# A change to a kernel

A Trainium2 kernel in raw Bass. Each change is traced through the code before it is run; then its result is given, and at the end why.

## The inputs

From the reference program:

~~~python
D_MODEL = 2048
BATCH = 1
SEQ = 512
DEPTH = 1
DEC_BATCH = 8
DEC_SEQ = 1
PAST_LEN = 4096
PAGE_SIZE = 128
D_HG = D_MODEL // 2
D_NSA = D_MODEL - D_HG
HG_DK = 128
HG_DV = 128
HG_HEADS = D_HG // HG_DK
HG_CHUNK = 32
NSA_DH = 64
NSA_HEADS = D_NSA // NSA_DH
NSA_KV_HEADS = 4
NSA_GROUP = NSA_HEADS // NSA_KV_HEADS
KV_DIM = NSA_KV_HEADS * NSA_DH
CMP_L = 32
CMP_D = 16
CMP_R = CMP_L // CMP_D
CMP_HID = 2 * NSA_DH
SLC_L = 64
N_SEL = 16
WINDOW = 512
SLC_QBLK = 16
WIN_QBLK = 128
D_IN = 4 * D_HG + 2 * D_NSA + 6 * KV_DIM + 3 * NSA_HEADS
ALPHA = (2.0 * DEPTH) ** 0.25
BETA = (8.0 * DEPTH) ** -0.25
LN_EPS = 1e-5
RMS_EPS = 1e-6
FORCED_SCORE = 1e4
kernel_name = 'hymba_hgrn2_nsa_decode_step'
_drawn_inputs = setup_inputs
def setup_inputs(seed: int = 0) -> dict:
    key = jax.random.key(seed)
    ks = jax.random.split(key, 16)
    nrm = jax.random.normal
    f32 = jnp.float32
    n_pages = PAST_LEN // PAGE_SIZE
    n_pool = (DEC_BATCH * n_pages * 5) // 4
    win_buf = min(WINDOW, PAST_LEN)
    x_prompt = nrm(ks[0], (BATCH, SEQ, D_MODEL), f32)
    x_sample = nrm(ks[1], (DEC_BATCH, DEC_SEQ, D_MODEL), f32)
    cache_kv = nrm(ks[2], (DEPTH, n_pool, PAGE_SIZE, 4, NSA_KV_HEADS, NSA_DH), f32)
    cache_win = nrm(ks[3], (DEPTH, DEC_BATCH, win_buf, 2, NSA_KV_HEADS, NSA_DH), f32)
    state_hgrn = 0.5 * nrm(ks[4], (DEPTH, DEC_BATCH, HG_HEADS, HG_DK, HG_DV), f32)
    page_table = jax.random.permutation(ks[5], n_pool)[:DEC_BATCH * n_pages].reshape(DEC_BATCH, n_pages).astype(jnp.int32)
    w_in = nrm(ks[6], (DEPTH, D_MODEL, D_IN), f32) * D_MODEL ** -0.5
    hg_lb = nrm(ks[7], (DEPTH + 1, D_HG), f32)
    hg_norm_g = 1.0 + 0.02 * nrm(ks[8], (DEPTH, D_HG), f32)
    cmp_w1 = nrm(ks[9], (DEPTH, 2, CMP_L, NSA_DH, CMP_HID), f32) * (CMP_L * NSA_DH) ** -0.5
    cmp_w2 = nrm(ks[10], (DEPTH, 2, CMP_HID, NSA_DH), f32) * CMP_HID ** -0.5
    cmp_pe = 0.5 * nrm(ks[11], (DEPTH, 2, CMP_L, NSA_DH), f32)
    w_out = nrm(ks[12], (DEPTH, D_MODEL, D_MODEL), f32) * (BETA * D_MODEL ** -0.5)
    ln_g = 1.0 + 0.02 * nrm(ks[13], (DEPTH, D_MODEL), f32)
    ln_b = 0.02 * nrm(ks[14], (DEPTH, D_MODEL), f32)
    return {'x_prompt': x_prompt, 'x_sample': x_sample, 'cache_kv': cache_kv, 'cache_win': cache_win,
            'state_hgrn': state_hgrn, 'page_table': page_table, 'w_in': w_in, 'hg_lb': hg_lb,
            'hg_norm_g': hg_norm_g, 'cmp_w1': cmp_w1, 'cmp_w2': cmp_w2, 'cmp_pe': cmp_pe,
            'w_out': w_out, 'ln_g': ln_g, 'ln_b': ln_b}
def setup_inputs(seed=0):
    import zlib
    import numpy as np
    out = dict(_drawn_inputs(seed))
    spreads = {}
    factors = {'cache_kv': 7.487, 'hg_norm_g': 8.0, 'ln_g': 2.755, 'ln_b': 2.788}
    for name, (base, spread) in spreads.items():
        noise = np.random.default_rng([zlib.crc32(name.encode()), seed]).standard_normal(out[name].shape)
        drawn = base * np.exp(spread * noise) if base else spread * noise
        out[name] = jnp.asarray(drawn.astype(out[name].dtype))
    for name, factor in factors.items():
        out[name] = (out[name] * factor).astype(out[name].dtype)
    return out
~~~

## The kernel

This version passes the check below. Parts that the changes do not touch are left out, as marked.

~~~python
from contextlib import ExitStack
import numpy as np
import concourse.bass as bass
from concourse import mybir
F32 = mybir.dt.float32
I32 = mybir.dt.int32
U32 = mybir.dt.uint32
ALU = mybir.AluOpType
ACT = mybir.ActivationFunctionType
AX_X = mybir.AxisListType.X
P = 128
D = 2048
KT = D // P
SEQ = 512
NB = 8
T = SEQ + NB
TH = T // 2
NQT = SEQ // P
HG = 8
KVH, G, DH = 4, 4, 64
CL, CD = 32, 16
# ... lines 22 to 26 left out
PSUB = SEQ // CD
PCMP = PSUB - 1
NBLK = PAST // SL
WIN = 512
LEVELS = (64, 32, 16, 8, 4, 2, 1)
NLEV = len(LEVELS) + 1
SCALE = DH ** -0.5
# ... lines 34 to 41 left out
C_ID, C_ONE, C_CAUS = 0, 128, 256
# ... lines 43 to 49 left out
C_EPS = C_OWN + 256
# ... lines 51 to 92 left out
    def sem(name):
        made.append(nc.alloc_semaphore(prefix + name))
        return made[-1]
    ctx.callback(release)
    return sem
class Leads:
    def __init__(self, *sems):
        self.sems = sems
    def give(self, eng):
        for s in self.sems:
            eng.sem_inc(s, 1)
    def after(self, eng, s, n):
        eng.wait_ge(s, n + any(s is x for x in self.sems))
def hgrn_phase(nc, io, keep):
    const, masks, oT = keep["const"], keep["masks"], keep["oT"]
    cst = lambda a, n: const[:, a:a + n]
    ident, ones = cst(C_ID, P), cst(C_ONE, P)
    with ExitStack() as ctx:
        sb = lambda name, shape, dt=F32: ctx.enter_context(nc.sbuf_tensor(name, shape, dt))
        ps = lambda name, shape: ctx.enter_context(nc.psum_tensor(name, shape, F32))
        sem = _semaphores(nc, ctx)
# ... lines 114 to 119 left out
        hp = sb("hp", [P, 4])
# ... lines 121 to 125 left out
        X = [sb(f"X{L}", [P, SEQ]) for L in LEVELS]
# ... lines 127 to 137 left out
        x_in, par_in = sem("x_in"), sem("par_in")
# ... lines 139 to 147 left out
        kd_t, kd_e, ds = sem("kd_t"), sem("kd_e"), sem("ds")
# ... lines 149 to 153 left out
        leads = Leads(st, o_e, lnm, fk, fin, at, st_out, new_out)
        after = leads.after
        block = ctx.enter_context(nc.Block())
        @block.gpsimd
        def _(pool):
            leads.give(pool)
        @block.sync
        def _(sp):
# ... lines 162 to 166 left out
            for a in range(4):
                sp.dma_start(xT[:, 4 * a:4 * a + 4], io["xT"][:, 4 * a:4 * a + 4]).then_inc(x_in, 16)
            sp.dma_start(w[1], io["w_in"][1]).then_inc(w_in[1], 16)
            def load(h, js):
                for j in js:
                    after(sp, proj, 4 * h + j - 1)
                    sp.dma_start(w[j % 2], io["w_in"][bass.ds(4 * h + j, 1)]
                                 .rearrange("a p k e -> p (a k) e")).then_inc(w_in[j % 2], 16)
            def states(h, last):
                after(sp, st, 4 * h + 4)
                sp.dma_start(io["hgrn_prompt"][bass.ds(h, 1)].rearrange("a k v -> k (a v)"),
                             St[:, 3, :]).then_inc(st_out, 16)
                after(sp, snew, h + 1)
                sp.dma_start(io["hgrn_sample"][:, bass.ds(h, 1)].rearrange("b a k v -> k (b a) v"),
# ... lines 181 to 183 left out
            def load_state(h):
                sp.dma_start(Sold[:], io["state"][:, bass.ds(h, 1)]
# ... lines 186 to 196 left out
        def _(pe):
# ... lines 198 to 209 left out
            def turn_values(h):
# ... lines 211 to 213 left out
                for c in range(NQT):
                    mm = nc.tensor.transpose(pM[:, c, :], hi[:, c * P:(c + 1) * P], ident)
                mm.then_inc(v_t, 1)
                after(pe, fk, h + 1)
                nc.tensor.transpose(pO[0:NB, 0:P], kT[:, SEQ:T], ident)
                nc.tensor.transpose(pO[0:NB, P:2 * P], hi[:, SEQ:T], ident).then_inc(s_t, 1)
            def turn_decayed(h):
                after(pe, kd_r, h + 1)
                after(pe, v_e, h + 1)
                for c in range(NQT):
                    mm = nc.tensor.transpose(pM[:, c, :], kd[:, c * P:(c + 1) * P], ident)
# ... lines 225 to 231 left out
            def state_terms(h):
# ... lines 233 to 235 left out
                mm.then_inc(ds, 1)
            def levels(h, c):
# ... lines 238 to 243 left out
                cols = slice(c * P, (c + 1) * P)
                for n in range(NLEV):
                    left, right = (X[n], X[n]) if n < 7 else (kT, hq)
                    mm = nc.tensor.matmul(lev[:, n, :], left[:, cols], right[:, cols], start=True, stop=True)
                mm.then_inc(lv, 1)
            def outputs(h):
                after(pe, s_e, h + 1)
                for c in range(NQT):
                    cols = slice(c * P, (c + 1) * P)
# ... lines 253 to 270 left out
            after(pe, x_in, 64)
# ... lines 272 to 301 left out
        def _(act):
            def empty(h, j, free=None):
# ... lines 304 to 306 left out
                nc.scalar.activation(raw[j][:].rearrange("p (a t) -> p a t", a=2), pj[j % 2][:, :, 0:TH],
                                     ACT.Copy).then_inc(evac, 1)
            def first(h):
                after(act, evac, 4 * h + 1)
                after(act, fk, h)
                nc.scalar.activation(en[:], hf[:], ACT.Sigmoid)
                nc.scalar.activation(ep[:], hf[:], ACT.Sigmoid, scale=-1.0).then_inc(exps, 1)
                after(act, evac, 4 * h + 4)
                after(act, fin, h)
                nc.scalar.activation(gg[:], hg[:], ACT.Sigmoid).then_inc(eg, 1)
# ... lines 317 to 321 left out
                for n in range(7):
                    after(act, dlev, 7 * h + n + 1)
                    nc.scalar.activation(X[n][:], X[n][:], ACT.Exp).then_inc(elev, 1)
            def values(h):
                after(act, v_t, h + 1)
                nc.scalar.activation(Vn[:], pM[:], ACT.Copy).then_inc(v_e, 1)
            def decayed(h):
                after(act, kd_t, h + 1)
                nc.scalar.activation(kdn[:], pM[:], ACT.Copy).then_inc(kd_e, 1)
            def norm(h):
                after(act, ms, h + 1)
                nc.scalar.activation(rs[:, 0:SEQ].rearrange("p (a b) -> p a b", a=4), lev[:, 0:4, :], ACT.Ln,
                                     scale=1.0 / P, bias=const[:, C_EPS:C_EPS + 1]).then_inc(lnm, 1)
                nc.scalar.activation(rs[:, SEQ:T], lev[:, 4, 0:NB], ACT.Ln,
                                     scale=1.0 / P, bias=const[:, C_EPS:C_EPS + 1]).then_inc(lnm, 1)
# ... lines 337 to 357 left out
        def _(v):
# ... lines 359 to 375 left out
            def gates(h):
                nc.vector.tensor_copy(hp[:, 0:2].unsqueeze(2), lbx[:, 3:5, bass.ds(h, 1)])
                nc.vector.tensor_copy(hp[:, 2:3], normg[:, bass.ds(h, 1)]).then_inc(hp_ready, 1)
# ... lines 379 to 389 left out
                for n, L in enumerate(LEVELS):
                    a, x = halves(A[:], L), halves(X[n][:], L)
# ... lines 392 to 394 left out
            def decays(h):
# ... lines 396 to 400 left out
                for n, L in enumerate(LEVELS):
                    after(v, elev, 7 * h + n + 1)
                    x = halves(X[n][:], L)
# ... lines 404 to 420 left out
            def prompt_states(h):
                after(v, ds, h + 1)
# ... lines 423 to 436 left out
            def finish(h):
# ... lines 438 to 449 left out
                nc.vector.tensor_tensor(oT[:, bass.ds(h, 1), :].rearrange("p a t -> p (a t)"), osb[:], gg[:],
# ... lines 451 to 459 left out
def projection_phase(nc, io, keep):
    xT, w, hN = keep["xT"], keep["w"], keep["hN"]
    with ExitStack() as ctx:
        sem = _semaphores(nc, ctx)
# ... lines 464 to 467 left out
        leads = Leads(*evac)
        after = leads.after
# ... lines 470 to 472 left out
        def _(pool):
            leads.give(pool)
        def filled(n, i):
            return (hN[:, bass.ds(2 * i + n, 1), :].rearrange("p s (a t) -> p (s a) t", a=2), pj[n][:, :, 0:TH])
        @block.sync
        def _(sp):
            def load(n, i):
                sp.dma_start(w[n], io["w_in"][bass.ds(4 * HG + 2 * i + n, 1)]
# ... lines 481 to 504 left out
        def _(act):
            with act.Fori(0, pairs + 1) as i:
                after(act, proj, 2 * i + 1)
                nc.scalar.activation(*filled(0, i), ACT.Copy).then_inc(evac[0], 1)
# ... lines 509 to 513 left out
class Chain:
    def __init__(self, eng, sem, i, n, plain=None):
        self.eng, self.sem, self.start, self.n, self.k, self.plain = eng, sem, i * n, n, 0, plain
    def __call__(self, instruction, before_plain=False):
        instruction.then_inc(self.sem, 1)
        self.k += 1
        self.eng.wait_ge(self.sem, self.start + self.k)
        if before_plain:
            self.plain(self.eng)
    def end(self):
        assert self.k == self.n, self.k
def rows_phase(nc, io, keep):
    const, hN, NV, gN, gS = (keep[n] for n in ("const", "hN", "NV", "gN", "gS"))
    w1, w2p, w2v, hb = keep["w1"], keep["w2p"], keep["w2v"], keep["hb"]
    kcT, vc = keep["kcT_p"], keep["vc_p"]
    ident = const[:, C_ID:C_ID + P]
    with ExitStack() as ctx:
        sb = lambda name, shape, dt=F32: ctx.enter_context(nc.sbuf_tensor(name, shape, dt))
        ps = lambda name, shape: ctx.enter_context(nc.psum_tensor(name, shape, F32))
        sem = _semaphores(nc, ctx)
        kvn = sb("kv_new", [NB, 6 * KVH * DH])
        pe_in = sb("pe_in", [P, 2, CL // 2])
        XT = keep["xT"][:].rearrange("p k t -> p (k t)")[:, NQT * 1536:NQT * 1536 + 2 * KVH * CD // 2 * PSUB]
        XT = XT.rearrange("p (a h j n) -> p a h j n", a=2, h=KVH, j=CD // 2)
        sg = sb("sg_p", [P, 2, KVH, PCMP])
        hs = sb("hs_p", [P, 2, KVH, PCMP])
# ... lines 540 to 542 left out
        pH = ps("pH", [P, 2, KVH, 32])
# ... lines 544 to 547 left out
        bias, bias_r = sem("bias"), sem("bias_r")
        gsig, gmul, bg_t = sem("gsig"), sem("gmul"), sem("bg_t")
        xc, hid, hsig, hs_r, kct, kv_r = (sem(n) for n in ("xc", "hid", "hsig", "hs_r", "kct", "kv_r"))
# ... lines 551 to 553 left out
        def _(sp):
            sp.dma_start(pe_in[:], io["pe"]).then_inc(par_in, 16)
            sp.dma_start(w1[:], io["w1"]).then_inc(par_in, 16)
# ... lines 557 to 567 left out
        def _(pe):
            for n, (c, g) in enumerate(groups):
                if n >= 2:
                    pe.wait_ge(copied, n - 1)
                cols, m = (slice(c * P, (c + 1) * P), P) if c < NQT else (slice(SEQ, T), NB)
                for s in range(4):
                    mm = nc.tensor.transpose(tb[n % 2][0:m, s * P:(s + 1) * P], hN[:, KV0 + 4 * g + s, cols], ident)
                mm.then_inc(turned, 1)
            for c in range(NQT):
                mm = nc.tensor.transpose(pK[:, c * P:(c + 1) * P], hN[:, BG0, c * P:(c + 1) * P], ident)
            mm.then_inc(bg_t, 1)
            pe.wait_ge(par_in, 48)
            for kind in range(2):
                for n in range(CL // 2):
                    mm = nc.tensor.matmul(pB[:, kind:kind + 1], w1[:, kind, n, :], pe_in[:, kind, n:n + 1],
                                          start=(n == 0), stop=(n == CL // 2 - 1))
            mm.then_inc(bias, 1)
            pe.wait_ge(xc, 4 * KVH)
            for kind in range(2):
                for n in range(CL // 2):
                    r, jp = divmod(n, CD // 2)
                    mm = nc.tensor.matmul(pH[:, kind, :, 0:PCMP], w1[:, kind, n, :],
                                          XT[:, kind, :, jp, r:r + PCMP],
                                          start=(n == 0), stop=(n == CL // 2 - 1))
            mm.then_inc(hid, 1)
            pe.wait_ge(hs_r, 2)
            pe.wait_ge(w2s, 2)
            pe.wait_ge(gated, 1)
            for hp in range(2):
                for par in range(2):
                    nc.tensor.matmul(pK[:, hp * 32:hp * 32 + PCMP], w2p[:, par, :], hs[:, 0, 2 * hp + par, :],
                                     start=(par == 0), stop=(par == 1))
            for h in range(KVH):
                mm = nc.tensor.matmul(pK[0:PCMP, 64 + h * DH:64 + (h + 1) * DH], hs[:, 1, h, :], w2v[:, 1, :],
# ... lines 602 to 604 left out
        def _(act):
            act.wait_ge(bg_t, 1)
            nc.scalar.activation(gN[:].rearrange("p c n -> p (c n)"), pK[:], ACT.Sigmoid).then_inc(gated, 1)
            for n in range(3):
                nc.scalar.activation(gS[0:16, n, :], hN[32 * n:32 * n + 16, BG0, SEQ:T], ACT.Sigmoid)
            for n in range(NG // 2):
                if n:
                    act.wait_ge(gmul, n)
                nc.scalar.activation(gx[:], hN[:, NG0 + 2 * n:NG0 + 2 * n + 2, :], ACT.Sigmoid).then_inc(gsig, 1)
            act.wait_ge(hid, 1)
            act.wait_ge(bias_r, 1)
            for kind in range(2):
                nc.scalar.activation(sg[:, kind], pH[:, kind, :, 0:PCMP], ACT.Sigmoid,
                                     bias=hb[:, kind:kind + 1]).then_inc(hsig, 1)
        @block.gpsimd
        def _(pool):
            for n in range(2 * KVH):
                par = n % 2
                rows = (hN[par * DH:(par + 1) * DH, KV0 + n // 2, 0:SEQ]
                        .rearrange("p (n j a) -> p a j n", j=CD // 2, a=2))
                for a in range(2):
                    nc.gpsimd.tensor_copy(XT[a * DH:(a + 1) * DH, n // KVH, n % KVH], rows[:, a]).then_inc(xc, 1)
# ... lines 627 to 633 left out
        def _(v):
            for n, (c, g) in enumerate(groups):
                v.wait_ge(turned, n + 1)
                dst, m = (NV[:, c, :], P) if c < NQT else (kvn[:], NB)
                nc.vector.tensor_copy(dst[:, g * 512:(g + 1) * 512], tb[n % 2][0:m, :]).then_inc(copied, 1)
            v.wait_ge(bias, 1)
            nc.vector.tensor_copy(hb[:], pB[:, 0:2]).then_inc(bias_r, 1)
# ... lines 641 to 645 left out
            for kind in range(2):
                v.wait_ge(hsig, 2)
                nc.vector.scalar_tensor_tensor(hs[:, kind], pH[:, kind, :, 0:PCMP], hb[:, kind:kind + 1],
                                               sg[:, kind], ALU.add, ALU.mult).then_inc(hs_r, 1)
# ... lines 650 to 655 left out
def prompt_phase(nc, io, keep):
    const, hN, NV, gN, oT = (keep[n] for n in ("const", "hN", "NV", "gN", "oT"))
    kcT, vc = keep["kcT_p"], keep["vc_p"]
    ident = const[:, C_ID:C_ID + P]
    NU = 2 * NQT
    with ExitStack() as ctx:
        sb = lambda name, shape, dt=F32: ctx.enter_context(nc.sbuf_tensor(name, shape, dt))
        ps = lambda name, shape: ctx.enter_context(nc.psum_tensor(name, shape, F32))
        sem = _semaphores(nc, ctx)
# ... lines 665 to 681 left out
        S = {n: sem("p_" + n) for n in names.split()}
        (q_r, k_r, c_s, c_add, c_max, c_sub, c_exp, c_mul, c_sum, c_top, c_rd, ct, ct_e, s_p, m_d, m_x, nm_r, p_e,
         pt, pe_a, pe_v, pv, rd_a, rd_b, a0, a1, a2, on, ot, fin, cn, cn1) = S.values()
        leads = Leads(*S.values())
        after = leads.after
# ... lines 687 to 690 left out
        def _(pool):
            leads.give(pool)
            with pool.Fori(0, 2) as hp:
                after(pool, pv, hp * 4 * NU)
                for n in range(2):
                    nc.gpsimd.tensor_copy(Kf[:, n, :], hN[:, bass.ds(hp + KV0 + 4 * n + 4, 1), 0:SEQ]
                                          .rearrange("p a t -> p (a t)"))
                nc.gpsimd.tensor_copy(kcf[:], kcT[:, bass.ds(hp, 1), :].rearrange("p a t -> p (a t)"))
                with pool.Fori(0, G) as g:
                    i = hp * G + g
                    after(pool, s_p, i * NU)
                    nc.gpsimd.tensor_copy(Q[:], hN[:, bass.ds(i, 1), 0:SEQ].rearrange("p a t -> p (a t)")
                                          ).then_inc(q_r, 1)
        @block.tensor
        def _(pe):
            def scores(i, u):
                par, qt = divmod(u, NQT)
                rows, cols, n = slice(par * DH, (par + 1) * DH), slice(qt * P, (qt + 1) * P), width(u)
                after(pe, p_e, i * NU + max(u - 1, 0))
                for br in range(2):
                    mm = nc.tensor.matmul(pS[u % 2][:, br, 0:n], Q[rows, cols], Kf[rows, br, 0:n],
                                          start=True, stop=True)
                mm.then_inc(s_p, 1)
            def turn(i, u):
# ... lines 715 to 720 left out
                for br in range(2):
                    for c in range(width(u) // P):
                        mm = nc.tensor.transpose(pT[:, br, c, :], Pb[u % 2][:, br, c * P:(c + 1) * P], ident)
                mm.then_inc(pt, 1)
            def values(i, hp, u):
# ... lines 726 to 729 left out
                for br, kind in ((0, 3), (1, 5)):
                    k = width(u) // P
                    for c in range(k):
                        nc.tensor.matmul(pC[:, 256 + DH * br:256 + DH * br + DH], PT[u % 2][:, br, c, :],
                                         NV[:, c, bass.ds(hp * P + (kind * 256 + par * DH), DH)],
                                         start=(c == 0), stop=(c == k - 1))
                nc.tensor.matmul(pC[:, 256 + 2 * DH:256 + 3 * DH], PTc[0:PCMP, u, :],
                                 vc[0:PCMP, bass.ds(hp * P + par * DH, DH)],
                                 start=True, stop=True).then_inc(pv, 1)
            def step(hp, g):
# ... lines 740 to 744 left out
                for u in range(NU):
                    par, qt = divmod(u, NQT)
                    rows, cols = slice(par * DH, (par + 1) * DH), slice(qt * P, (qt + 1) * P)
                    bank = pC if par == 0 else pX[:].rearrange("p q n -> p (q n)")
                    mm = nc.tensor.matmul(bank[:, 32 * qt:32 * qt + PCMP], Q[rows, cols], kcf[rows, :],
# ... lines 750 to 756 left out
                for u in range(NU):
                    par, qt = divmod(u, NQT)
                    mm = nc.tensor.transpose(pT[0:PCMP, par, qt, :], cs[:, par, qt, 0:PCMP], ident)
# ... lines 760 to 768 left out
                for qt in range(NQT):
                    mm = nc.tensor.transpose(pX[:, qt, :], oN[:, qt].rearrange("p a d -> p (a d)"), ident)
# ... lines 771 to 775 left out
        def _(act):
            def exps(i, u):
# ... lines 778 to 781 left out
                for br in range(2):
                    ins = nc.scalar.activation(Pb[u % 2][:, br, 0:n], pS[u % 2][:, br, 0:n], ACT.Exp,
                                               bias=nm[u % 2][:, br:br + 1], scale=SCALE,
                                               accum_out=den[:, u, br:br + 1])
                ins.then_inc(p_e, 1)
            def empty(i, u):
# ... lines 788 to 790 left out
                nc.scalar.activation(PT[u % 2][:, 0, 0:n, :], pT[:, 0, 0:n, :], ACT.Copy).then_inc(pe_a, 1)
# ... lines 792 to 803 left out
        def _(v):
# ... lines 805 to 820 left out
            def compressed_scores(i):
# ... lines 822 to 825 left out
                for par in range(2):
                    ins = nc.vector.tensor_tensor(s[:, par, :, 0:PCMP],
# ... lines 828 to 830 left out
                ins.then_inc(c_add, 1)
# ... lines 832 to 836 left out
            def compressed_weights(i):
                after(v, c_exp, i + 1)
                for par in range(2):
                    ins = nc.vector.tensor_tensor(cs[:, par], cs[:, par], cm, ALU.mult)
                ins.then_inc(c_mul, 1)
# ... lines 842 to 854 left out
            def combine(i, head0, u):
# ... lines 856 to 863 left out
                nc.vector.tensor_tensor(rd[:, 2:3], crd[:, par, qt:qt + 1], gate[:, 0, bass.ds(head, 1)], ALU.mult)
                nc.vector.tensor_tensor(rd[:, 0:2].unsqueeze(2), rd[:, 0:2].unsqueeze(2),
                                        gate[:, 1:3, bass.ds(head, 1)], ALU.mult).then_inc(rd_b, 1)
# ... lines 867 to 878 left out
            def step(hp, g):
# ... lines 880 to 890 left out
                        top(i, u + 2)
                    if u + 1 < NU:
                        empty(i, u + 1)
                    combine(i, 2 * hp * G + g, u)
                after(v, ot, i + 1)
                nc.vector.tensor_tensor(oT[:, bass.ds(i + HG, 1), 0:SEQ].rearrange("p a t -> p (a t)"),
                                        pX[:].rearrange("p q t -> p (q t)"),
                                        hN[:, bass.ds(i + NG0, 1), 0:SEQ].rearrange("p a t -> p (a t)"),
                                        ALU.mult).then_inc(fin, 1)
            with v.Fori(0, 2) as hp:
                with v.Fori(0, G) as g:
                    step(hp, g)
def decode_phase(nc, io, keep):
    const, oT, gS, qS, ngS = (keep[n] for n in ("const", "oT", "gS", "qS", "ngS"))
    w1, w2p, w2v, hb = (keep[n] for n in ("w1", "w2p", "w2v", "hb"))
    R = KVH * G
    NSLC = (NSEL - 1) * SL + 1
# ... lines 908 to 921 stand in the diff
        Kg, Vg = sb("Kg", [P, NT, KVH, DH]), sb("Vg", [P, NT, KVH, DH])
        Wt = sb("Wt", [P, WIN // P, 2 * KVH * DH])
        KgT = sb("KgT", [P, 2, NT * P])
        KwT = KgT[:, :, 0:WIN]
        qbd = sb("qbd", [P, 2, R])
        pg, pw, pn = sb("pg", [R, NT * P]), sb("pw", [R, WIN]), sb("pn", [R, 260])
        pc = pw[:, 0:256]
        PTc, PTg, PTw = sb("PTcd", [P, 2, R]), sb("PTg", [P, NT, R]), sb("PTw", [P, WIN // P, R])
        col = sb("col", [R, 16])
        acc, om = sb("acc", [R, KVH * DH]), sb("om", [R, KVH * DH])
        ohs = sb("ohs", [P, 2, G])
        i4, i16 = sb("i4", [R, NBLK]), sb("i16", [R, NBLK])
        sc, sc2 = sb("sc", [KVH, NBLK]), sb("sc2", [KVH, NBLK])
        top8, idx8 = sb("top8", [KVH, NSEL]), sb("idx8", [KVH, NSEL], U32)
        idxf, base = sb("idxf", [KVH, NSEL]), sb("base", [KVH, NSEL])
        rb = sb("rb", [KVH, NB, NBLK])
        rhs = sb("rhs", [KVH, 2, KVH, NT])
        gi = sb("gi", [P, 2 * KVH * NT], I32)
        pages = sb("pages", [KVH, NB * NPAGE], I32)
        tb = [ps(f"dtb{n}", [P, 512]) for n in range(2)]
        pH = [ps(f"dpH{n}", [P, 512]) for n in range(2)]
        pK, pO = ps("dpK", [P, 512]), ps("dpO", [P, 512])
# ... lines 944 to 951 stand in the diff
        ct, cev = [sem("ct0"), sem("ct1")], [sem("cev0"), sem("cev1")]
        hid, sgm, hs_r = ([sem(f"{n}{b}") for b in range(2)] for n in ("hid", "sgm", "hs"))
        k2, k2_e = sem("k2"), sem("k2_e")
        init, bchain, cchain, rb_r = (sem(n) for n in ("init", "bchain", "cchain", "rb_r"))
        q_r, cs, nm_c, e_c, pn_r, ptc, ptc_e, pv_c, acc_r = (
            sem(n) for n in ("q_r", "cs", "nm_c", "e_c", "pn_r", "ptc", "ptc_e", "pv_c", "acc_r"))
        imp_r, imp, rhs_r, ix, gi_r = (sem(n) for n in ("imp_r", "imp", "rhs_r", "ix", "gi_r"))
# ... lines 959 to 965 stand in the diff
        def plain(eng):
            eng.sem_inc(passed, 1)
        def steps(eng, do, at_c):
            def step(b, first=False, last=False):
                for item in ORDER:
                    if item == "C":
                        if not first:
                            at_c(b - 1)
                    else:
                        do(item, b, last)
            step(0, first=True)
            with eng.Fori(1, NB - 1) as b:
                step(b)
            step(NB - 1, last=True)
            at_c(NB - 1)
        def following(g, b, last):
            return (g + 1, b) if g < 3 else None if last else (0, b + 1)
        @block.sync
        def _(sp):
# ... lines 985 to 1001 stand in the diff
                plain(sp)
                win = lambda a, n: io["win"][bass.ds(b, 1), 1 + 4 * a:1 + 4 * (a + n)].rearrange(
                    "a (p t) e -> p (a t) e", p=n)
                new = lambda a, n: io["new_rows"][bass.ds(b, 1), a:a + n]
                sp.dma_start(Wt[0:112], win(0, 112)).then_inc(w_in, 16)
                sp.dma_start(Wt[112:127], win(112, 15)).then_inc(w_in, 16)
                sp.dma_start(Wt[127:128, 0:3], io["win"][bass.ds(b, 1), 509:512]).then_inc(w_in, 16)
                sp.dma_start(Wt[127:128, 3], new(1024, 512)).then_inc(w_in, 16)
                for t, a in ((Kg, 512), (Vg, 768)):
                    sp.dma_start(t[SL:SL + 1, NT - 1].rearrange("p h d -> p (h d)"), new(a, 256)).then_inc(new_in, 16)
                sp.wait_ge(w_in, 64 * b + 64)
                plain(sp)
                sp.dma_start(io["win_sample"][bass.ds(b, 1)].rearrange("a (p t) e -> p (a t) e", p=P),
                             Wt[:]).then_inc(w_out, 16)
            rows(0)
            with sp.Fori(1, NB) as b:
                rows(b)
                window(b - 1)
            window(NB - 1)
            after(sp, w_out, 16 * NB)
        @block.gpsimd
        def _(pool):
            leads.give(pool)
            table = cache.rearrange("g r (s d) -> (g r s) d", d=DH)
# ... lines 1026 to 1032 stand in the diff
                plain(pool)
                for kind, tile in enumerate((Kg, Vg)):
                    for h in range(KVH):
                        for t in range(NT):
                            n = P if t < NT - 1 else SL
                            a = (kind * KVH + h) * NT + t
                            pool.indirect_dma_start(
                                out=tile[0:n, t, h, :], out_offset=None, in_=table,
                                in_offset=bass.IndirectOffsetOnAxis(ap=gi[0:n, a:a + 1], axis=0),
                            ).then_inc(g_in, 16)
# ... lines 1043 to 1070 stand in the diff
                        mm.then_inc(hid[g % 2], 1)
                    if n % 2 == 0 and then:
                        turn(*then, n // 2)
                if g == 3:
                    for n in range(2):
                        after(pe, ev[n], 16 * b + (16 if last else 20))
            def second(g, b):
# ... lines 1078 to 1084 stand in the diff
                                                  hs[g % 2][:, 2 * hp + par, :], start=(par == 0), stop=(par == 1))
                else:
                    for h in range(KVH):
                        mm = nc.tensor.matmul(pK[:, h * DH:(h + 1) * DH], hs[g % 2][:, h, :], w2v[:, 1, :],
                                              start=True, stop=True)
                mm.then_inc(k2, 1)
            def scores(out, keys, n, a=0):
                for hp in range(2):
                    mm = nc.tensor.matmul(out[0:R, a:a + n], qbd[:, hp, :], keys[:, hp, a:a + n],
                                          start=(hp == 0), stop=(hp == 1))
                return mm
            def chosen(b):
                pe.wait_ge(g_in, 1024 * b + 1024)
                pe.wait_ge(new_in, 32 * b + 32)
                units = [(Kg, hp, tq) for hp in range(2) for tq in range(2)] + [(Wt, hp, 0) for hp in range(2)]
                for u, (src, hp, tq) in enumerate(units):
                    if u >= 2:
                        pe.wait_ge(cev[u % 2], 3 * b + u // 2)
# ... lines 1103 to 1107 left out
                    for j in range(4):
                        t = 4 * tq + j
                        n = SL + 1 if src is Kg and t == NT - 1 else P
                        rows = (Kg[0:n, t, 2 * hp:2 * hp + 2, :].rearrange("p h d -> p (h d)") if src is Kg
                                else Wt[:, t, hp * P:(hp + 1) * P])
                        mm = nc.tensor.transpose(tb[u % 2][:, j * P:j * P + n], rows, ident[0:n, 0:n])
# ... lines 1114 to 1119 left out
                for t in range(NT):
                    n = min(P, NSLC - t * P)
                    mm = nc.tensor.transpose(tb[0][0:n, t * R:(t + 1) * R], pg[:, t * P:t * P + n], ident[0:R, 0:R])
                mm.then_inc(pts, 1)
                pe.wait_ge(pts_e, b + 1)
                after(pe, acc_r, b + 1)
# ... lines 1126 to 1130 left out
                after(pe, e_w, b + 1)
                plain(pe)
                for t in range(WIN // P):
                    mm = nc.tensor.transpose(tb[1][:, t * R:(t + 1) * R], pw[:, t * P:(t + 1) * P], ident[0:R, 0:R])
# ... lines 1135 to 1142 left out
                for hp in range(2):
                    mm = nc.tensor.transpose(tb[0][:, hp * R:(hp + 1) * R], om[:, hp * P:(hp + 1) * P],
                                             ident[0:R, 0:R])
                mm.then_inc(omt, 1)
                after(pe, c_done, b + 1)
            def blocks(b):
                after(pe, k2_e, 4 * b + 4)
# ... lines 1150 to 1153 left out
                for nt in range(2):
                    n = min(P, NCMP - nt * P)
                    mm = nc.tensor.transpose(tb[0][0:n, nt * R:(nt + 1) * R], pn[:, 1 + nt * P:1 + nt * P + n],
                                             ident[0:R, 0:R])
# ... lines 1158 to 1161 left out
                                 start=True, stop=True).then_inc(imp, 1)
                pe.wait_ge(ptc_e, b + 1)
                for nt in range(2):
                    n = min(P, NCMP - nt * P)
                    mm = nc.tensor.matmul(pO[0:R, 0:256], PTc[0:n, nt, :], vc[0:n, nt, :],
                                          start=(nt == 0), stop=(nt == 1))
                mm.then_inc(pv_c, 1)
                pe.wait_ge(rhs_r, b + 1)
                plain(pe)
                for a in range(2):
                    mm = nc.tensor.matmul(pK[:, 128:128 + KVH * NT], const[0:KVH, C_HALF + a * P:C_HALF + (a + 1) * P],
                                          rhs[:, a].rearrange("p h t -> p (h t)"), start=(a == 0), stop=(a == 1))
                mm.then_inc(ix, 1)
                after(pe, gi_r, b + 1)
            def do(item, b, last):
                if item == "B":
                    blocks(b)
                elif item[0] == "H":
# ... lines 1180 to 1192 stand in the diff
                src = tb[n][:].rearrange("p (s q) -> p q s", q=CD // ROWS)
                a = j % 2
                for par in range(2):
                    dst = XT[g % 2][a * DH:(a + 1) * DH, j // 2:CD // 2:2, 2 * hp + par, 0:HSUB]
# ... lines 1197 to 1209 stand in the diff
            for u in range(n, 6, 2):
                dst, hp, tq = units[u]
                eng.wait_ge(ct[n], 3 * b + u // 2 + 1)
                if u >= 4:
                    eng.wait_ge(ss, b + 1)
                m = 512 if u >= 4 or tq == 0 else NSLC - 512
                dst = dst[:, hp, tq * 512:tq * 512 + m]
                if n == 0:
                    nc.vector.tensor_copy(dst, tb[0][:, 0:m]).then_inc(cev[0], 1)
                else:
                    nc.scalar.activation(dst, tb[1][:, 0:m], ACT.Copy).then_inc(cev[1], 1)
        @block.scalar
        def _(act):
            def sigmoid(g, b):
# ... lines 1224 to 1230 stand in the diff
                nc.scalar.activation(pg[:, 0:NSLC], pS[0:R, 0:NSLC], ACT.Exp, bias=col[:, 4:5], scale=SCALE,
                                     accum_out=col[:, 5:6]).then_inc(e_s, 1)
                act.wait_ge(nm_w, b + 1)
                nc.scalar.activation(pw[:], pS[0:R, 0:WIN], ACT.Exp, bias=col[:, 8:9], scale=SCALE,
                                     accum_out=col[:, 9:10]).then_inc(e_w, 1)
            def do(item, b, last):
                if item[0] == "H":
                    g = int(item[1])
                    then = following(g, b, last)
# ... lines 1240 to 1253 stand in the diff
            V = nc.vector
# ... lines 1255 to 1266 stand in the diff
                    V.tensor_copy(vc[:, half, :], pK[:, 0:KVH * DH]).then_inc(k2_e, 1)
            def queries(b):
                for hp in range(2):
                    for par in range(2):
                        rows = slice(par * DH, (par + 1) * DH)
                        a = hp * 2 * G + par * G
                        ins = V.tensor_copy(qbd[rows, hp, a:a + G].unsqueeze(2),
                                            qS[rows, hp * G:(hp + 1) * G, bass.ds(b, 1)])
                ins.then_inc(q_r, 1)
            def chosen(b):
                c = Chain(v, cchain, b, 10)
                empty_chosen(V, b)
                v.wait_ge(ss, b + 1)
                c(V.tensor_reduce(col[:, 3:4], pS[0:R, 0:NSLC], AX_X, ALU.max))
                V.tensor_scalar(col[:, 4:5], col[:, 3:4], -SCALE, None, ALU.mult).then_inc(nm_s, 1)
                v.wait_ge(sw, b + 1)
                c(V.tensor_reduce(col[:, 7:8], pS[0:R, 0:WIN], AX_X, ALU.max))
# ... lines 1284 to 1290 left out
                after(v, e_w, b + 1)
                c(V.reciprocal(col[:, 5:6], col[:, 5:6]))
                c(V.reciprocal(col[:, 9:10], col[:, 9:10]))
                c(V.tensor_tensor(col[:, 5:6], col[:, 5:6], gS[:, 1, bass.ds(b, 1)], ALU.mult))
                c(V.tensor_tensor(col[:, 9:10], col[:, 9:10], gS[:, 2, bass.ds(b, 1)], ALU.mult))
# ... lines 1296 to 1306 left out
                V.tensor_tensor(oT[:, HG:2 * HG, bass.ds(b + SEQ, 1)], ohs[:].rearrange("p a g -> p (a g)").unsqueeze(2),
                                ngS[:, :, bass.ds(b, 1)], ALU.mult).then_inc(c_done, 1)
            def blocks(b):
# ... lines 1310 to 1334 left out
                c(V.tensor_tensor(oh, oh, rb[:, bass.ds(b, 1), :].to_broadcast([KVH, NSEL, NBLK]), ALU.mult))
                c(V.tensor_reduce(base[:], oh, AX_X, ALU.add))
                for a in range(2):
                    half = base[:].rearrange("p (t a) -> p a t", a=2)[:, a:a + 1, :]
                    ins = V.tensor_tensor(rhs[:, a], half.to_broadcast([KVH, KVH, NT]),
                                          const[0:KVH, C_EXP:C_EXP + 32].rearrange("p (h t) -> p h t", t=NT),
                                          ALU.mult)
                ins.then_inc(rhs_r, 1)
                v.wait_ge(pv_c, b + 1)
                V.tensor_scalar(acc[:], pO[0:R, 0:256], gS[:, 0, bass.ds(b, 1)], None, ALU.mult).then_inc(acc_r, 1)
                v.wait_ge(ix, b + 1)
                V.tensor_tensor(gi[:].rearrange("p (a n) -> p a n", a=2),
                                pK[:, 128:128 + KVH * NT].unsqueeze(1).to_broadcast([P, 2, KVH * NT]),
                                const[:, C_ROW:C_ROW + 64].rearrange("p (a n) -> p a n", a=2),
                                ALU.add).then_inc(gi_r, 1)
                c.end()
            def do(item, b, last):
                g = int(item[1]) if len(item) > 1 else None
                if item[0] == "H":
                    then = following(g, b, last)
# ... lines 1355 to 1369 stand in the diff
                                      ALU.mult, ALU.add)
# ... lines 1371 to 1377 stand in the diff
    NC = D // 512
    tiles = [(t * P, P) for t in range(NQT)] + [(SEQ, NB)]
    with ExitStack() as ctx:
        sb = lambda name, shape, dt=F32: ctx.enter_context(nc.sbuf_tensor(name, shape, dt))
        sem = _semaphores(nc, ctx, "o_")
        w = [sb(f"wo{n}", [P, KT, 512]) for n in range(2)]
        z = [sb(f"z{n}", [P, D]) for n in range(len(tiles))]
        gb = sb("gb", [P, 2, D])
        st = sb("stat", [P, len(tiles), 4])
        junk = sb("junk", [P, 512])
        bank = [ctx.enter_context(nc.psum_tensor(f"py{n}", [P, 512], F32)) for n in range(8)]
        w_in = [sem("w_in0"), sem("w_in1")]
        x_in, gb_in, y_out = sem("x_in"), sem("gb_in"), sem("y_out")
        mm_r, add_r = sem("mm"), sem("add")
        s0, s1, s2, s3, s4, s5, s6, s7 = (sem(f"s{n}") for n in range(8))
        nt = len(tiles)
        block = ctx.enter_context(nc.Block())
        @block.sync
        def _(sp):
            def load(c):
                sp.dma_start(w[c % 2][:], io["w_out"][c]).then_inc(w_in[c % 2], 16)
            load(0)
            for n, (t0, m) in enumerate(tiles):
                sp.dma_start(z[n][0:m], io["x"][t0:t0 + m]).then_inc(x_in, 16)
# ... lines 1402 to 1423 left out
        def _(act):
            for n, (t0, m) in enumerate(tiles):
# ... lines 1426 to 1429 left out
                for c in range(NC):
                    ins = nc.scalar.activation(sq[c][0:m, :], z[n][0:m, c * 512:(c + 1) * 512], ACT.Square,
                                               accum_out=st[0:m, n, c:c + 1])
                ins.then_inc(s3, 1)
                act.wait_ge(s4, n + 1)
                nc.scalar.activation(st[0:m, n, 1:2], st[0:m, n, 0:1], ACT.Ln, scale=1.0 / D,
                                     bias=const[0:m, C_EPS + 1:C_EPS + 2]).then_inc(s5, 1)
# ... lines 1437 to 1439 left out
        def _(v):
            v.wait_ge(x_in, 16 * nt)
            v.wait_ge(gb_in, 16)
            V = nc.vector
# ... lines 1444 to 1471 left out
def build(nc, io):
    with ExitStack() as ctx:
        def tile(stack, name, shape):
            keep[name] = stack.enter_context(nc.sbuf_tensor(name, shape, F32))
# ... lines 1476 to 1482 left out
        tile(ctx, "w1", [P, 2, CL // 2, 2 * DH])
        tile(ctx, "w2v", [P, 2, DH])
        tile(ctx, "w2p", [P, 2, P])
        tile(ctx, "hb", [P, 2])
# ... lines 1487 to 1515 left out
def kernel(x_prompt, x_sample, cache_kv, cache_win, state_hgrn, page_table, w_in, hg_lb, hg_norm_g,
           cmp_w1, cmp_w2, cmp_pe, w_out, ln_g, ln_b):
# ... lines 1518 to 1525 left out
    rows = np.concatenate([np.arange(HG * P)] + [HG * P + o for o in own])
    wo = f(w_out)[0][rows].reshape(KT, P, 4, 512).transpose(2, 1, 0, 3)
    arrays = {
# ... lines 1529 to 1536 left out
        "cache": f(cache_kv)[0].reshape(-1, PAGE, 4 * KVH * DH),
        "win": f(cache_win)[0].reshape(NB, WIN, 2 * KVH * DH),
        "pages": f(page_table).reshape(1, NB * NPAGE),
        "w1": f(cmp_w1)[0].reshape(2, CL // 2, 2 * DH, 2 * DH).transpose(2, 0, 1, 3),
        "w2": f(cmp_w2)[0].transpose(1, 0, 2),
        "pe": f(cmp_pe)[0].reshape(2, CL // 2, 2 * DH).transpose(2, 0, 1),
        "w_out": wo,
# ... lines 1544 to 1564 left out
~~~

## The check

Each version is built for the chip and then run in the instruction-level simulator with its race detector on. The run must end, and the outputs must be finite and agree with the reference within bounds. A version can fail by a data race, a semaphore race, a deadlock, NaN or inf, wrong values, a read of memory that it has not written, or a refusal by the build. The simulator fills memory that was never written with NaN and refuses most reads of bytes that still belong to an earlier tile. The race detector takes semaphore waits and drains, with what follows from them, as order. Queue order serves between TensorE's matmuls and transposes, except in the row-tile case below; on another engine it does not order a compute instruction's write after an earlier compute instruction's read, whatever the distance. It also counts as data races, when nothing orders them, two engines on one PSUM bank and 32-partition quadrant, reads included; two matmuls from different row tiles of one tiling mode into one bank and quadrant; and two Pool instructions in which different Q7 cores both read or both write the same 16 partitions, the cores being counted from each operand's start partition. A wait on an engine's compute instruction covers its earlier compute instructions. Most reads of SBUF or PSUM bytes last written under another tensor's name are refused, padding included.

## Change 1, to the kernel above

~~~diff
--- before.py
+++ after.py
@@ -908,14 +908,14 @@
     NT = NSEL // 2
     HSUB, ROWS, NTILE = NSUB // 2, 4, NPAGE // 8
     SPAN = PAGE // ROWS
-    half_of = lambda g: 1 - g % 2
+    half_of = lambda g: 1 - g // 2
     ident = const[:, C_ID:C_ID + P]
     cache = io["cache"]
     with ExitStack() as ctx:
         sb = lambda name, shape, dt=F32: ctx.enter_context(nc.sbuf_tensor(name, shape, dt))
         ps = lambda name, shape: ctx.enter_context(nc.psum_tensor(name, shape, F32))
         sem = _semaphores(nc, ctx, "d_")
-        X = [[sb(f"X{k}{half}", [P, NTILE, ROWS, KVH * DH]) for half in range(2)] for k in range(2)]
+        X = [sb(f"Xp{half}", [P, NTILE, ROWS, 2 * KVH * DH]) for half in range(2)]
         XT = [sb(f"XT{n}", [P, CD // 2, KVH, HSUB + 1]) for n in range(2)]
         hs = [sb(f"hs{n}", [P, KVH, HSUB]) for n in range(2)]
         kcT, vc = sb("kcT", [P, 2, NSUB]), sb("vc", [P, 2, KVH * DH])
@@ -944,8 +944,8 @@
         pS = ps("dpS", [P, 1024])
         oh = pg[0:KVH].rearrange("p (s j) -> p s j", s=NSEL)
         pages_in, passed = sem("pages_in"), sem("passed")
-        x_in = [[sem(f"x_in{k}{half}") for half in range(2)] for k in range(2)]
-        x_free = [[sem(f"x_free{k}{half}") for half in range(2)] for k in range(2)]
+        x_in = [sem(f"x_in{half}") for half in range(2)]
+        x_free = [sem(f"x_free{half}") for half in range(2)]
         edge = [sem("edge0"), sem("edge1")]
         w_in, w_out, new_in, g_in = sem("w_in"), sem("w_out"), sem("new_in"), sem("g_in")
         tr, ev = [sem("tr0"), sem("tr1")], [sem("ev0"), sem("ev1")]
@@ -959,7 +959,7 @@
         ss, nm_s, e_s, sw, nm_w, e_w = (sem(n) for n in ("ss", "nm_s", "e_s", "sw", "nm_w", "e_w"))
         pts, pts_e, ptw, ptw_e, pv_s, pv_w, om_r, omt, c_done = (
             sem(n) for n in ("pts", "pts_e", "ptw", "ptw_e", "pv_s", "pv_w", "om_r", "omt", "c_done"))
-        leads = Leads(*x_free[0], *x_free[1], w_out, c_done, *ev, *hid, *hs_r, k2_e, acc_r, gi_r, e_w)
+        leads = Leads(*x_free, w_out, c_done, *ev, *hid, *hs_r, k2_e, acc_r, gi_r, e_w)
         after = leads.after
         block = ctx.enter_context(nc.Block())
         ORDER = "H0 H1 K0 H2 K1 H3 C K2 K3 B".split()
@@ -985,17 +985,16 @@
             sp.dma_start(pages[:], io["pages"].to_broadcast([KVH, NB * NPAGE])).then_inc(pages_in, 16)
             sp.wait_ge(pages_in, 16)
             def rows(b):
-                for g in range(4):
-                    k, half = g // 2, half_of(g)
-                    after(sp, x_free[k][half], b)
+                for half in (1, 0):
+                    after(sp, x_free[half], b)
                     plain(sp)
                     for n in range(NPAGE // 2):
                         t, a = divmod(n, P // SPAN)
                         page = sp.value_load(pages[0:1, bass.ds(b * NPAGE + (half * (NPAGE // 2) + n), 1)],
                                              min_val=0, max_val=cache.shape[0] - 1)
-                        sp.dma_start(X[k][half][a * SPAN:(a + 1) * SPAN, t],
-                                     cache[bass.ds(page, 1), :, k * KVH * DH:(k + 1) * KVH * DH]
-                                     .rearrange("a (n j) e -> (a n) j e", j=ROWS)).then_inc(x_in[k][half], 16)
+                        sp.dma_start(X[half][a * SPAN:(a + 1) * SPAN, t],
+                                     cache[bass.ds(page, 1), :, 0:2 * KVH * DH]
+                                     .rearrange("a (n j) e -> (a n) j e", j=ROWS)).then_inc(x_in[half], 16)
             def window(b):
                 after(sp, c_done, b)
                 after(sp, w_out, 16 * b)
@@ -1026,7 +1025,8 @@
             nc.gpsimd.memset(qbd[:], 0.0).then_inc(init, 1)
             nc.gpsimd.memset(pn[:], 0.0).then_inc(init, 1)
             nc.gpsimd.memset(sc[:], FORCED).then_inc(init, 1)
-            nc.gpsimd.memset(XT[0][:, :, :, HSUB:HSUB + 1], 0.0).then_inc(init, 1)
+            for n in range(2):
+                nc.gpsimd.memset(XT[n][:, :, :, HSUB:HSUB + 1], 0.0).then_inc(init, 1)
             with pool.Fori(0, NB) as b:
                 after(pool, gi_r, b + 1)
                 after(pool, c_done, b)
@@ -1043,28 +1043,28 @@
         @block.tensor
         def _(pe):
             def turn(g, b, u):
-                k, half = g // 2, half_of(g)
+                k, half = g % 2, half_of(g)
                 hp, j = divmod(u, 4)
                 if u == 0:
-                    pe.wait_ge(x_in[k][half], 256 * b + 256)
+                    pe.wait_ge(x_in[half], 256 * b + 256)
                 after(pe, ev[u % 2], 16 * b + 4 * g + u // 2)
                 for t in range(NTILE):
                     mm = nc.tensor.transpose(tb[u % 2][:, t * P:(t + 1) * P],
-                                             X[k][half][:, t, j, hp * P:(hp + 1) * P], ident)
+                                             X[half][:, t, j, (2 * k + hp) * P:(2 * k + hp + 1) * P], ident)
                 mm.then_inc(tr[u % 2], 1)
-                if u == 7:
+                if u == 7 and k == 1:
                     pe.wait_ge(tr[1], 16 * b + 4 * g + 4)
-                    pe.sem_inc(x_free[k][half], 1)
+                    pe.sem_inc(x_free[half], 1)
             def hidden(g, b, last):
                 for n in range(2):
                     after(pe, ev[n], 16 * b + 4 * g + 4)
-                    if g % 2:
-                        after(pe, edge[n], 2 * b + g // 2 + 1)
+                    if g >= 2:
+                        after(pe, edge[n], 2 * b + g - 1)
                 after(pe, hs_r[g % 2], 2 * b + g // 2)
                 then = following(g, b, last)
                 for n in range(CL // 2):
                     r, jp = divmod(n, CD // 2)
-                    mm = nc.tensor.matmul(pH[g % 2][:], w1[:, g // 2, n, :],
+                    mm = nc.tensor.matmul(pH[g % 2][:], w1[:, g % 2, n, :],
                                           XT[g % 2][:, jp, :, r:r + HSUB],
                                           start=(n == 0), stop=(n == CL // 2 - 1))
                     if n == CL // 2 - 1:
@@ -1078,7 +1078,7 @@
                 after(pe, hs_r[g % 2], 2 * b + g // 2 + 1)
                 after(pe, k2_e, 4 * b + g)
                 after(pe, gi_r, b)
-                if g < 2:
+                if g % 2 == 0:
                     for hp in range(2):
                         for par in range(2):
                             mm = nc.tensor.matmul(pK[:, hp * HSUB:(hp + 1) * HSUB], w2p[:, par, :],
@@ -1180,13 +1180,18 @@
                     hidden(int(item[1]), b, last)
                 else:
                     second(int(item[1]), b)
-            pe.wait_ge(init, 4)
+            pe.wait_ge(init, 5)
             for u in range(8):
                 turn(0, 0, u)
             steps(pe, do, chosen)
         def empty(eng, g, b):
             n = 0 if eng is nc.vector else 1
             after(eng, hid[g % 2], 2 * b + g // 2)
+            if g >= 2:
+                rows = slice(n * DH, (n + 1) * DH)
+                dst, src = XT[g % 2][rows, :, :, HSUB:HSUB + 1], XT[g % 2][rows, :, :, 0:1]
+                ins = nc.vector.tensor_copy(dst, src) if n == 0 else nc.scalar.activation(dst, src, ACT.Copy)
+                ins.then_inc(edge[n], 1)
             for u in range(n, 8, 2):
                 hp, j = divmod(u, 4)
                 eng.wait_ge(tr[n], 16 * b + 4 * g + u // 2 + 1)
@@ -1197,13 +1202,6 @@
                     s = src[par * DH:(par + 1) * DH]
                     ins = nc.vector.tensor_copy(dst, s) if n == 0 else nc.scalar.activation(dst, s, ACT.Copy)
                 ins.then_inc(ev[n], 1)
-        def hand_on(eng, g, b):
-            n = 0 if eng is nc.vector else 1
-            after(eng, ev[n], 16 * b + 4 * g + 4)
-            rows = slice(n * DH, (n + 1) * DH)
-            dst, src = XT[1][rows, :, :, HSUB:HSUB + 1], XT[0][rows, :, :, 0:1]
-            ins = nc.vector.tensor_copy(dst, src) if n == 0 else nc.scalar.activation(dst, src, ACT.Copy)
-            ins.then_inc(edge[n], 1)
         def empty_chosen(eng, b):
             n = 0 if eng is nc.vector else 1
             units = [(KgT, hp, tq) for hp in range(2) for tq in range(2)] + [(KwT, hp, 0) for hp in range(2)]
@@ -1224,7 +1222,7 @@
                 after(act, hid[g % 2], 2 * b + g // 2 + 1)
                 after(act, k2_e, 4 * b + max(g - 1, 0))
                 nc.scalar.activation(hs[g % 2][:].rearrange("p a n -> p (a n)"), pH[g % 2][:],
-                                     ACT.Sigmoid, bias=hb[:, g // 2:g // 2 + 1]).then_inc(sgm[g % 2], 1)
+                                     ACT.Sigmoid, bias=hb[:, g % 2:g % 2 + 1]).then_inc(sgm[g % 2], 1)
             def chosen(b):
                 empty_chosen(nc.scalar, b)
                 act.wait_ge(nm_s, b + 1)
@@ -1240,14 +1238,11 @@
                     if then:
                         empty(nc.scalar, *then)
                     sigmoid(g, b)
-                    if then and g % 2:
-                        hand_on(nc.scalar, *then)
                 elif item == "B":
                     act.wait_ge(nm_c, b + 1)
                     nc.scalar.activation(pc[:, 0:NCMP], pS[0:R, 0:NCMP], ACT.Exp, bias=col[:, 1:2], scale=SCALE,
                                          accum_out=col[:, 2:3]).then_inc(e_c, 1)
             empty(nc.scalar, 0, 0)
-            hand_on(nc.scalar, 0, 0)
             steps(act, do, chosen)
         @block.vector
         def _(v):
@@ -1255,12 +1250,12 @@
             def hidden(g, b):
                 v.wait_ge(sgm[g % 2], 2 * b + g // 2 + 1)
                 V.scalar_tensor_tensor(hs[g % 2][:].rearrange("p a n -> p (a n)"), pH[g % 2][:],
-                                       hb[:, g // 2:g // 2 + 1], hs[g % 2][:].rearrange("p a n -> p (a n)"),
+                                       hb[:, g % 2:g % 2 + 1], hs[g % 2][:].rearrange("p a n -> p (a n)"),
                                        ALU.add, ALU.mult).then_inc(hs_r[g % 2], 1)
             def second(g, b):
                 v.wait_ge(k2, 4 * b + g + 1)
                 half = half_of(g)
-                if g < 2:
+                if g % 2 == 0:
                     V.tensor_copy(kcT[:, :, half * HSUB:(half + 1) * HSUB],
                                   pK[:, 0:2 * HSUB].rearrange("p (a n) -> p a n", a=2)).then_inc(k2_e, 1)
                 else:
@@ -1355,15 +1350,13 @@
                     if then:
                         empty(V, *then)
                     hidden(g, b)
-                    if then and g % 2:
-                        hand_on(V, *then)
                 elif item[0] == "K":
                     second(g, b)
                 else:
                     queries(b)
                     blocks(b)
             v.wait_ge(pages_in, 16)
-            v.wait_ge(init, 4)
+            v.wait_ge(init, 5)
             r3 = rb[:].rearrange("p b (g a) -> p (b g) a", a=2)
             for a in range(2):
                 ins = V.tensor_scalar(r3[:, :, a:a + 1], pages[:].unsqueeze(2), float(PAGE), float(SL * a),
@@ -1371,7 +1364,6 @@
             ins.then_inc(rb_r, 1)
             v.wait_ge(rb_r, 1)
             empty(V, 0, 0)
-            hand_on(V, 0, 0)
             steps(v, do, chosen)
 def output_phase(nc, io, keep):
     const, oT = keep["const"], keep["oT"]
~~~

### Trace

Step 1, hunks in order.
1. `half_of` becomes `1 - g // 2`. `X` goes from four tiles to two of double width (`Xp0`, `Xp1`).
2. `x_in` and `x_free` become one semaphore per half.
3. `Leads` takes `*x_free`.
4. `rows(b)` loads halves 1, 0, both kinds in one DMA per page.
5. Pool clears the pad column `HSUB` of both `XT` tiles, giving five `init` increments.
6. `turn` uses `k = g % 2` and the new column index; `x_free` is given only at `k == 1`. `hidden` waits on `edge` for `g >= 2` and takes `w1[:, g % 2]`.
7. `second` on PE chooses the K form by `g % 2 == 0`.
8. `pe.wait_ge(init, 5)`. `empty` gains an edge copy inside one tile, `XT[g % 2]`.
9. `hand_on` is removed, with its `after(eng, ev[n], ...)`.
10. ScalarE: bias index `g % 2`, `hand_on` calls removed.
11. VectorE: the same, plus the `g % 2` test in `second`.
12. `v.wait_ge(init, 5)` and the last `hand_on` call removed.

Step 2, order of groups. With `k = g % 2` and `half = 1 - g // 2`: g0 is K of half 1, g1 is V of half 1, g2 is K of half 0, g3 is V of half 0. `XT[0]` now always holds K and `XT[1]` V. The weights `w1[:, g % 2]`, the bias `hb[:, g % 2]`, and the two tests in `second` follow that order. Do kind and half agree everywhere? In `turn`, columns `(2 * k + hp) * P` run over 0, 128 for K and 256, 384 for V, within the 512 loaded from `0:2 * KVH * DH`. They agree.

Step 3, space. Four tiles of NTILE·4·256 floats become two of NTILE·4·512, the same sum. Nothing grows.

Step 4, loads. Per half `range(NPAGE // 2)` is 16 trips of 16, so `x_in[half]` rises by 256 per b, matching `256 * b + 256`. For g0 and g1 the wait on `x_in[1]` is the same value, already met on the second. `x_free[half]` is given once per b, at u = 7 of g1 (half 1) and g3 (half 0), after `pe.wait_ge(tr[1], 16 * b + 4 * g + 4)`. TensorE order puts the g0 transposes earlier. `after(sp, x_free[half], b)` reads 1, 2, ..., 8 with the lead. For b = 1, half 0 needs the turn of g3 at b = 0, done inside `hidden(2, 0)`, before `window(0)` is needed. No cycle appears.

Step 5, init and the pad. `init`: memsets of `qbd`, `pn`, `sc` and two pads give 5, as waited. From b = 1 on, the pad of `XT[0]` at g0 is not zero but the edge of g2 of the previous b. Does that reach an output? The pad enters only with r = 1 at the last column, sub-block 255. The printed readers stop before it: `pS[0:R, 0:NCMP]`, and `vc[0:n, nt, :]` with `n = min(P, NCMP - nt * P)`. NCMP lies in lines left out, but prompt code has `PCMP = PSUB - 1` and the decode code uses the same split. The stale value is finite in any case.

Step 6, edge counts. Each of `edge[0]` and `edge[1]` rises at g2 and g3, two per b. `hidden` waits for `2 * b + g - 1`: at b = 0, 1 for g2 and 2 for g3; at b = 7, 15 and 16. `edge` is not in `leads`, so no extra one is added. Counts agree.

Step 7, the new copy against what came earlier. `empty(eng, 2, b)` begins with `after(eng, hid[0], 2 * b + 1)`, so `hidden(0, b)` has finished. It had waited on `ev[n]` for all of g0, so column 0 was fully written. The pad's earlier reader is that same matmul group. So the edge copy's read of column 0 and write of the pad are ordered after everything before.

Step 8, the new copy against what comes next on its own engine. Take VectorE, n = 0, b = 0, g = 2. The new lines read
`dst, src = XT[g % 2][rows, :, :, HSUB:HSUB + 1], XT[g % 2][rows, :, :, 0:1]`
with rows 0:64, so `XT[0][0:64, :, :, 0:1]` is read. Then comes u = 0: hp = 0, j = 0, a = 0, and the copy writes
`dst = XT[g % 2][a * DH:(a + 1) * DH, j // 2:CD // 2:2, 2 * hp + par, 0:HSUB]`,
that is `XT[0][0:64, 0:8:2, par, 0:128]`. Column 0 at j = 0, 2, 4, 6 and heads 0, 1 is overwritten. This is a write after a read by the same engine. The only wait between is `eng.wait_ge(tr[n], 16 * b + 4 * g + u // 2 + 1)`, here `tr[0] >= 9`. Nothing waits on `edge[0]` on this engine.

Step 9, does `tr[0] >= 9` carry the edge copy by transitivity? The ninth increment is `turn(2, 0, 0)`, issued by PE inside `hidden(1, 0)` through `turn(*then, n // 2)`. Before it PE has waited `after(pe, ev[0], 8)`, which VectorE reaches at the end of g1's copies, ahead of the edge copy. `hidden(1, 0)` has `g >= 2` false, so it waits on no `edge`; `after(pe, hs_r[1], 0)` is met by the lead. PE first waits on `edge` at `hidden(2, 0)`, later. So `turn(2, 0, 0)` can complete before the edge copy starts, and the wait says nothing about it. From u = 2 on, `turn(2, 0, 2)` waits for `ev[0]` after u = 0's copy, which covers the earlier edge copy, so only the first u is exposed.

Step 10, would the engine's queue supply the order? Under the check's rule, queue order outside TensorE does not order a write after an earlier read. The Trainium skill's VectorE page says the DRAIN between Vector instructions is a start-to-start gap and not a data-visibility fence. No explicit drain instruction stands there.

Step 11, the same on ScalarE: rows 64:128 are read, then u = 1 has j = 1, a = 1 and writes rows 64:128, `0:8:2`, heads 0, 1, columns 0:128. Its wait is `tr[1] >= 9`, whose transpose waited `ev[1]` from g1 only. The same exposure. Group 3 repeats it on `XT[1]`, and every b after.

Step 12, the removed code. `hand_on` read `XT[0]` and wrote `XT[1]`; PE waited on `edge` at the start of the odd `hidden`, and the turns feeding the next overwrite of `XT[0]` were issued after that wait. That ordering goes away because the edge is now read in `empty`, whose tile is overwritten by turns issued one `hidden` before the `edge` wait.

Step 13, remaining places. `vc` is now written at K1; the last reader, `blocks(b - 1)`, precedes `gi_r`, and `second` waits `after(pe, gi_r, b)`, then VectorE waits `k2`. `sigmoid` waits `k2_e` of `4 * b + g - 1`, covering the earlier reader of `hs[g % 2]`. Operands of the edge copies are SBUF to SBUF in one quadrant start, legal.

Step 14, weighing. Values, counts and space hold; the one fault is the unordered overwrite of column 0 after the edge copy reads it, present at b = 0, g = 2 on both engines and on any schedule. The forecast is a report of a data race on `XT0` in the decode phase.

Verdict before the run: it fails with a data race (chance of passing: 6 in 100).

### Result

The version failed with a data race.

~~~text
RaceCondition: Single-core race (core 0)
WRITE(XT0) without proper synchronization with prior op READ(XT0) which is DVE instruction #1260, but this WRITE is only synchronized with DVE instructions through #1258.
Prior Instruction I-5453 : DVE TensorCopy wait:S[d_hid0]>=2 out=[dt.float32@XT0_set+128:[[4128, 64], [129, 32]]] in=[dt.float32@XT0_set:[[4128, 64], [129, 32]]]  update:S[d_edge0]++1
Current Instruction I-5455 : DVE TensorCopy wait:S[d_tr0]>=9 out=[dt.float32@XT0_set:[[4128, 64], [1032, 4], [1, 128]]] in=[dt.float32@dtb0_set:[[512, 64], [1, 4], [4, 128]]] 
~~~

## Trying a fix

Steps 8 and 9 found this: I-5453 is the edge copy reading `XT0` (DVE #1260), I-5455 the u = 0 copy overwriting column 0; `d_tr0>=9` covers only #1258. Each engine needs its own `edge[n]` wait after the copy, which also mends ScalarE (step 11) and group 3.

~~~diff
--- before.py
+++ after.py
@@ -1193,4 +1193,5 @@
                 ins = nc.vector.tensor_copy(dst, src) if n == 0 else nc.scalar.activation(dst, src, ACT.Copy)
                 ins.then_inc(edge[n], 1)
+                eng.wait_ge(edge[n], 2 * b + g - 1)
             for u in range(n, 8, 2):
                 hp, j = divmod(u, 4)
~~~

The engine now waits for its own edge copy to complete before u = 0 or u = 1 overwrites column 0. `edge` has no lead, and `2 * b + g - 1` counts exactly the copies issued so far, so the wait blocks on nothing later. The copy itself needs only `hid`, which PE reaches first, so no cycle forms. The remaining risk is a second fault hidden behind this one, chiefly the stale pad of `XT[0]` from b = 1 on, whose readers partly lie in left-out lines. Chance of passing: 88 in 100.

The patched version passed the check.

The pass confirms that the wait on `edge[n]` closes the reported pair; the patched version was not run on a chip. The patch cures the fault on both engines and both groups, as `empty` is their shared code. Waits on PE for both `edge` semaphores before u = 0 of `turn` in groups 2 and 3 would be another place, untested. The pass also speaks against the feared fault in the pad, for these inputs.

## Why change 1 failed

The deciding rule is the check's: off TensorE, queue order does not order a write after an earlier read. Before the change, the odd `hidden` waited on `edge` before issuing the turns for the next fill of `XT[0]`. Whether a chip is harmed is open: the Trainium skill's VectorE page measures stale read-after-write, not this write-after-read, and its PSUM page calls the queue strict FIFO.

The trace in hindsight. Steps 8 and 9 decided it, and steps 11 and 12 hold: the first extends the pair to ScalarE and group 3, which the message does not name, and the second names the earlier protection. In step 13, `4 * b + g - 1` is `4 * b` at g = 0 by the code's `max(g - 1, 0)`; its conclusion holds.

Step 5 rested on `NCMP`, whose line is left out, so its claim that the pad reaches no output was partly a guess. The pass of the patched version, which keeps that stale pad, supports it: no output left the check's bounds for these inputs in the simulator. The same pass supports the counts of steps 4 and 6 and the reordering in steps 2 and 13.

Step 10 cites no write-after-read measurement, so it leaves the chip open.

To carry over. When, on an engine other than TensorE, a copy out of a buffer is moved in front of the same engine's refill of that buffer, trace whether a drain or a wait before the refill covers that copy. A wait covers it directly, as in the patch, or through an increment made by something that had itself waited for the copy or for a later compute instruction of its engine. Here the `tr` turns were issued one `hidden` before the `edge` wait, so they carried no such order.
